# A change to a kernel

A Trainium2 kernel in raw Bass. Each change is traced through the code before it is run; then its result is given, and at the end why.

## The inputs

From the reference program:

~~~python
D_MODEL = 1024
BATCH = 1
SEQ = 512
DEPTH = 1
RET_HEADS = 4
RET_DK = 64
RET_DV = 128
RET_CHUNK = 128
DSA_HEADS = 8
DSA_KV_HEADS = 2
DSA_HD = 64
IDX_HEADS = 8
IDX_HD = 64
TOPK_MAX = 256
Q_BLOCK = 128
N_EXPERTS = 32
TOP_K = 4
D_EXPERT = D_MODEL
SWIGLU_LIMIT = 7.0
SWIGLU_ALPHA = 1.702
MOE_BLOCK = 128
EPS = 1e-6
RET_W = RET_HEADS * RET_DV
DSA_W = DSA_HEADS * DSA_HD
MIX_W = RET_W + DSA_W
IN_SPLITS = (RET_HEADS * RET_DK,
             RET_HEADS * RET_DK,
             RET_W,
             RET_W,
             DSA_HEADS * DSA_HD,
             DSA_KV_HEADS * DSA_HD,
             DSA_KV_HEADS * DSA_HD,
             IDX_HEADS * IDX_HD,
             IDX_HD,
             IDX_HEADS)
IN_COLS = sum(IN_SPLITS)
kernel_name = 'hybrid_retention_dsa_moe_layer'
_drawn_inputs = setup_inputs
def setup_inputs(seed: int = 0) -> dict:
    key = jax.random.key(seed)
    ks = jax.random.split(key, 16)
    f32 = jnp.float32
    def nrm(k, shape, scale):
        return jax.random.normal(k, shape, f32) * scale
    return {
        'x': nrm(ks[0], (BATCH, SEQ, D_MODEL), 1.0),
        'c': nrm(ks[1], (BATCH, D_MODEL), 1.0),
        'ada_w': nrm(ks[2], (DEPTH, D_MODEL, 6 * D_MODEL), 0.5 * D_MODEL ** -0.5),
        'ada_b': nrm(ks[3], (DEPTH, 6 * D_MODEL), 0.02),
        'norm1_g': 1.0 + nrm(ks[4], (DEPTH, D_MODEL), 0.02),
        'w_in': nrm(ks[5], (DEPTH, D_MODEL, IN_COLS), D_MODEL ** -0.5),
        'mix_scale': 1.0 + nrm(ks[6], (DEPTH, MIX_W), 0.02),
        'w_o': nrm(ks[7], (DEPTH, MIX_W, D_MODEL), MIX_W ** -0.5),
        'norm2_g': 1.0 + nrm(ks[8], (DEPTH, D_MODEL), 0.02),
        'router_w': nrm(ks[9], (DEPTH, D_MODEL, N_EXPERTS), D_MODEL ** -0.5),
        'router_b': nrm(ks[10], (DEPTH, N_EXPERTS), 0.01),
        'w_gu': nrm(ks[11], (DEPTH, N_EXPERTS, D_MODEL, 2 * D_EXPERT), D_MODEL ** -0.5),
        'b_gu': nrm(ks[12], (DEPTH, N_EXPERTS, 2 * D_EXPERT), 0.01),
        'w_down': nrm(ks[13], (DEPTH, N_EXPERTS, D_EXPERT, D_MODEL), D_EXPERT ** -0.5),
        'b_down': nrm(ks[14], (DEPTH, N_EXPERTS, D_MODEL), 0.01),
        'final_g': 1.0 + nrm(ks[15], (D_MODEL,), 0.02),
    }
def setup_inputs(seed=0):
    import zlib
    import numpy as np
    out = dict(_drawn_inputs(seed))
    spreads = {}
    factors = {'norm1_g': 3.105,
     'mix_scale': 6.937,
     'norm2_g': 11.527,
     'router_b': 21.462,
     'b_gu': 43.538,
     'b_down': 180.167,
     'final_g': 22.802}
    for name, (base, spread) in spreads.items():
        noise = np.random.default_rng([zlib.crc32(name.encode()), seed]).standard_normal(out[name].shape)
        drawn = base * np.exp(spread * noise) if base else spread * noise
        out[name] = __import__('jax').numpy.asarray(drawn.astype(out[name].dtype))
    for name, factor in factors.items():
        out[name] = (out[name] * factor).astype(out[name].dtype)
    return out
~~~

## The kernel

This version passes the check below. Parts that the changes do not touch are left out, as marked.

~~~python
import math
from contextlib import ExitStack
import numpy as np
import concourse.bass as bass
from concourse import mybir
ALU = mybir.AluOpType
ACT = mybir.ActivationFunctionType
AX = mybir.AxisListType
F32 = mybir.dt.float32
F32R = mybir.dt.float32r
BF16 = mybir.dt.bfloat16
I32 = mybir.dt.int32
U32 = mybir.dt.uint32
P = 128
D = 1024
S = 512
T = S // P
KD = D // P
EPS = 1e-6
RH, RDV = 4, 128
AH, AG, HD = 8, 2, 64
# ... lines 22 to 24 left out
K = 4
# ... lines 26 to 33 left out
LOG_G = [math.log1p(-2.0 ** (-5 - h)) for h in range(RH)]
SLOPE = [2.0 ** (-8.0 * (h + 1) / AH) for h in range(AH)]
# ... lines 36 to 43 left out
PARTS = 4
HALF = SLOT // 2
AHEAD = 4
# ... lines 47 to 54 left out
A_AV = A_AK + 1
A_AQ = A_AV + 1
A_VT = A_AQ + 1
# ... lines 58 to 77 stand in the diff
          w_gu, b_gu, w_down, b_down, final_g, out):
    x = x.rearrange("b s d -> (b s) d")
    out = out.rearrange("b s d -> (b s) d")
    ada_w, w_in, w_o, router_w = ada_w[0], w_in[0], w_o[0], router_w[0]
    w_gu, b_gu, w_down, b_down = w_gu[0], b_gu[0], w_down[0], b_down[0]
    xn2_dram = nc.dram_tensor("xn2_rows", (S, D), F32, kind="Internal").ap()
    g_dram = nc.dram_tensor("g_rows", (2, D), F32, kind="Internal").ap()
    y_dram = nc.dram_tensor("expert_rows", (S * K, D), F32, kind="Internal").ap()
    ctx = ExitStack()
    with ctx:
        def sb(name, shape, dt=F32):
            return ctx.enter_context(nc.sbuf_tensor(name, shape, dt))
        def sem(name):
            return ctx.enter_context(nc.semaphore(name))
        banks = ctx.enter_context(nc.psum_tensor("bank", [P, 4096], F32))
        bank = [banks[:, 512 * i:512 * i + 512] for i in range(8)]
# ... lines 94 to 97 left out
        area_at = nc.sbuf_base - 4 * AREA
        def view(at, *dims):
            n = int(np.prod(dims))
            assert at + n <= AREA, (at, dims)
            v = area[:, at:at + n]
            if len(dims) == 2:
                v = v.rearrange("p (a b) -> p a b", a=dims[0])
            if len(dims) == 3:
                v = v.rearrange("p (a b c) -> p a b c", a=dims[0], b=dims[1])
# ... lines 107 to 113 stand in the diff
        rv = view(5120, T, 512)
        rgs = view(7168, T, 512)
        av = view(9216, T, 128)
        iw = view(9728, T, IH)
        iwT = view(16672, S)[0:IH, :]
        avT = view(7168, S)
        xn = view(3072, T, D)
        h_whole = [view(0 if k < 4 else 7168, 4, S)[:, k % 4, :] for k in range(KD)]
        acc = view(9760, 4096)
# ... lines 123 to 131 stand in the diff
        score = view(16672, 1152)
        SC_AT = [None, 0, 256, 640]
        work = view(17824, 512)
        decay = view(15136, RH, S)
# ... lines 136 to 155 left out
        ident = sb("ident", [P, P])
# ... lines 157 to 160 left out
        after = dist[:, P:2 * P]
# ... lines 162 to 166 left out
        epsc = sb("epsc", [P, 1])
        vecT = sb("vecT", [P, 72])
# ... lines 169 to 173 left out
        a1 = sb("a1", [P, KD])
        a2 = sb("a2", [P, KD])
        ss = sb("ss", [P, 16])
# ... lines 177 to 185 stand in the diff
        idxf = sb("idxf", [P, T * K])
        dgate = sb("dgate", [P, T, K])
# ... lines 188 to 196 left out
        gidx = sb("gidx", [P, 1], U32)
        sidx = sb("sidx", [P, 1], U32)
# ... lines 199 to 204 stand in the diff
        act_hi = nc.alloc_sbuf_tensor_at("act_hi", [P, KD, P], F32R, offset=area_at + 4 * 5632)
        act_lo = nc.alloc_sbuf_tensor_at("act_lo", [P, KD, P], F32R, offset=area_at + 4 * 6656)
        with ExitStack() as first:
            h_lo = first.enter_context(nc.sbuf_tensor("h_lo", [P, KD, S], F32R))
            h_hi = first.enter_context(nc.sbuf_tensor("h_hi", [P, KD, S], F32R))
        ring_more = sb("ring_more", [P, 2 * SLOT])
        with ExitStack() as second:
            hT = second.enter_context(nc.sbuf_tensor("hT", [P, KD, S], F32))
            ro = hT[:, 0:4, :].rearrange("p t (h e) -> p t h e", h=RH)
        x_hi = sb("x_hi", [P, KD, P], F32R)
# ... lines 215 to 232 left out
        rest_scaled, rest_used = sem("rest_scaled"), [sem("rest_used_even"), sem("rest_used_odd")]
        w_hi_ready, w_lo_ready, rg_half = sem("w_hi_ready"), sem("w_lo_ready"), sem("rg_half")
        wo_used = sem("wo_used")
        act_full, act_taken = sem("act_full"), sem("act_taken")
        dve_full, dve_taken = sem("dve_full"), sem("dve_taken")
# ... lines 238 to 245 left out
        decay_raw, decay_ready = sem("decay_raw"), sem("decay_ready")
        g_bias_in, g_stored = sem("g_bias_in"), sem("g_stored")
# ... lines 248 to 255 stand in the diff
        places_ready, places_used = sem("places_ready"), sem("places_used")
        table_in, table_full = sem("table_in"), sem("table_full")
# ... lines 258 to 268 left out
        prod_ready, y_ready = sem("prod_ready"), sem("y_ready")
# ... lines 270 to 289 left out
        QUERY = [A_AQ] + [A_VT + 1 + m for m in range(3)]
# ... lines 291 to 300 left out
        def abank(j):
            return bank[j % 3]
        def hbank(k):
            return bank[1 + k % 7]
        def dbank(j):
            return bank[3] if j == D_RG + T - 1 else bank[4 + j % 3]
        class Opening:
            def __init__(self, i):
                self.i, self.n0 = i, CHUNKS * i
            def at(self, c):
# ... lines 311 to 316 left out
        class Later:
            def __init__(self, i):
                self.i = i
            def at(self, c):
# ... lines 321 to 326 left out
        def rows_of(t):
            rows = ring[:, t * K * D:(t + 1) * K * D] if t < T - 1 else ring_more[:]
# ... lines 329 to 333 left out
        def _(sp):
# ... lines 335 to 341 left out
            def load(n, dst, src):
                sp.dma_start(dst, src).then_inc(landed[n % SLOTS], 16)
# ... lines 344 to 346 left out
            WIN_COLS = [None, 2304, 2560, 2048, None, None, 0, 256, 1024, 1280, 512, 768]
            def slot_free(n):
# ... lines 349 to 351 left out
                elif which == "B":
                    k, half = divmod(LOAD_B.index(n), 2)
# ... lines 354 to 356 left out
            def w_in_load(i, n):
# ... lines 358 to 361 left out
                    load(n, d[:, :, 128:136], win[:, :, 2880:2888])
                elif i in (4, 5):
# ... lines 364 to 370 stand in the diff
                                q.then_inc(landed[n % SLOTS], 16)
                            else:
                                q.then_inc(query_in[i - 4], 16)
                else:
                    at = WIN_COLS[i]
                    load(n, wcols(n), win[:, :, at:at + 256])
            for n, which in enumerate(SEQUENCE):
# ... lines 378 to 384 left out
                elif which == "B":
                    k, half = divmod(LOAD_B.index(n), 2)
# ... lines 387 to 393 left out
            def down_chunk(period, c, q, e):
                s = period.raw_slot(c)
                src = w_down[e, 2 * q * P:(2 * q + 2) * P, :].rearrange("(p k) n -> p k n", k=2)
                sp.dma_start(raw(s).rearrange("p (k n) -> p k n", k=2), src).then_inc(raw_in[s], 16)
            def raw_free(period, c):
                sp.wait_ge(lo_ready, period.at(c) - (SLOTS - 1))
            def opening(i, e):
                period = Opening(i)
                for c in range(GU):
# ... lines 403 to 408 left out
                    elif c == 5:
                        sp.wait_ge(dve_full, D_["o31"] + 1)
# ... lines 411 to 450 left out
        def _(pool):
            steps = [0]
            def done(ins):
                steps[0] += 1
                ins.then_inc(pool_step, 1)
                pool.wait_ge(pool_step, steps[0])
            done(nc.gpsimd.memset(ones[:], 1.0))
            done(nc.gpsimd.memset(epsc[:], EPS))
            done(nc.gpsimd.memset(future[:], 0.0))
            done(nc.gpsimd.affine_select(out=ident[:], in_=ones[:], compare_op=ALU.is_equal, fill=0.0, base=0,
# ... lines 461 to 463 left out
            done(nc.gpsimd.iota(dist[:], pattern=[[1, S]], base=-384, channel_multiplier=-1,
# ... lines 465 to 467 left out
            for b in range(4):
                done(nc.gpsimd.iota(eid[32 * b:32 * b + 32, :], pattern=[[0, 1]], base=0, channel_multiplier=1,
# ... lines 470 to 475 stand in the diff
                pool.wait_ge(rest_scaled, i + 1)
                if k > 0:
                    pool.wait_ge(rest_used[half], k)
                nc.gpsimd.tensor_tensor(o, slot(LOAD_B[n]), o, ALU.add).then_inc(rest_used[half], 1)
# ... lines 480 to 483 left out
            pool.wait_ge(dve_taken, D_RG + T)
            nc.gpsimd.iota(decay[:, RH - 1, :], pattern=[[1, S]], base=0, channel_multiplier=-1,
                           allow_small_or_imprecise_dtypes=True).then_inc(decay_raw, 1)
            for h in range(RH):
# ... lines 488 to 499 left out
            pool.wait_ge(dve_taken, D_GROW + 4)
            pool.dma_start(g_dram.rearrange("(o a) d -> o (a d)", o=1), g_vals).then_inc(g_stored, 16)
# ... lines 502 to 508 stand in the diff
                pool.dma_start(b_raw[32 * j:32 * j + 32, 0:2048], b_gu).then_inc(bias_in, 16)
                pool.dma_start(b_raw[32 * j:32 * j + 32, 2048:3072], b_down).then_inc(bias_in, 16)
# ... lines 511 to 518 left out
            last_token, last_row = pool.to_reg(S - 1), pool.to_reg(S * K - 1)
# ... lines 520 to 523 left out
            def choose_bias(sel, at, ready):
                pool.tensor_copy(sel[:], hot96[:, at].broadcast_to((96, P))).then_inc(ready, 1)
# ... lines 526 to 543 left out
            def store(i, before, now):
                pool.wait_ge(d_bias_used, i)
                choose_bias(sel_d, now, sel_d_ready)
                pool.wait_ge(y_ready, i + 1)
# ... lines 548 to 583 left out
        def _(a):
            steps = [0]
            def done(ins):
                steps[0] += 1
                ins.then_inc(act_step, 1)
                a.wait_ge(act_step, steps[0])
            def copy(dst, src, scale=1.0):
                return nc.scalar.activation(dst, src, ACT.Copy, scale=scale)
            def affine(dst, src, scale, bias):
                return nc.scalar.activation(dst, src, ACT.Identity, scale=scale, bias=bias)
            a.wait_ge(small_in, 16 * 5)
            nc.scalar.activation(csig[:], cs[:], ACT.Sigmoid).then_inc(csig_ready, 1)
            for t in range(T):
# ... lines 597 to 603 stand in the diff
                copy(xn[:, t, :], xs[:, t, :], ri[:, t:t + 1]).then_inc(xn_ready, 1)
            j = A_VEC
            a.wait_ge(act_full, j + 1)
            copy(vecT[:], abank(j)[:, 0:72]).then_inc(act_taken, 1)
            def rest_scale(low, high):
                for n in B_POOL:
                    k, r = n // 2, LOAD_B[n]
                    if low < r < high:
                        a.wait_ge(landed[r % SLOTS], 16 * (r // SLOTS + 1))
                        copy(slot(r), slot(r), sc_c[:, k:k + 1]).then_inc(rest_scaled, 1)
            def w_hi_part(h):
# ... lines 615 to 625 left out
                copy(split_half(w_hi, h), w_half(h)).then_inc(w_hi_ready, 1)
# ... lines 627 to 629 left out
            for k in range(KD):
                j = A_HT + k
                a.wait_ge(act_full, j + 1)
                if k < H_DVE:
                    affine(h_hi[:, k, :], hbank(k)[:], a1[:, k:k + 1], modA[:, k:k + 1]).then_inc(act_taken, 1)
                else:
                    affine(h_whole[k], hbank(k)[:], a1[:, k:k + 1], modA[:, k:k + 1]).then_inc(act_taken, 1)
                    a.wait_ge(act_taken, j + 1)
                    copy(h_hi[:, k, :], h_whole[k]).then_inc(h_hi_ready, 1)
            for h in range(2, AHEAD):
                w_hi_part(h)
            def take(j, dst, scale=1.0, src=None):
                a.wait_ge(act_full, j + 1)
                copy(dst, abank(j)[:] if src is None else src, scale).then_inc(act_taken, 1)
            take(A_IK, ikT)
            w_hi_part(4)
            take(A_IW, iwT, 1.0, abank(A_IW)[0:IH, :])
            w_hi_part(5)
            for m in range(4):
                take(A_IQ + m, iqT[:, m, :])
                w_hi_part(6 + m)
            take(A_IT, iw, W_IDX, abank(A_IT)[:, 0:T * IH].rearrange("p (t h) -> p t h", t=T))
            for n in range(3 * IH):
                t = 1 + n // IH
                a.wait_ge(act_full, A_SC + n + 1)
                if n >= 3:
                    a.wait_ge(rel_added, n - 2)
                nc.scalar.activation(rel[:, n % 3, 0:(t + 1) * P], abank(A_SC + n)[:, 0:(t + 1) * P],
                                     ACT.Relu).then_inc(act_taken, 1)
            take(A_AK, akT)
            w_hi_part(10)
# ... lines 661 to 667 stand in the diff
            for m in range(2):
                take(A_RQ + m, rqT[:, m, :])
                w_hi_part(16 + m)
            for m in range(2):
                take(A_RK + m, rkT[:, m, :], HD ** -0.5)
# ... lines 673 to 676 left out
            def sigmoid_rg(t):
                a.wait_ge(dve_full, D_RG + t + 1)
                if t >= 2:
                    a.wait_ge(dve_taken, D_RG + t - 1)
                nc.scalar.activation(rel[:, t % 2, :], dbank(D_RG + t)[:], ACT.Sigmoid).then_inc(rgsig_ready, 1)
# ... lines 682 to 684 left out
            for c in range(2):
                for t in range(T):
                    take(A_RV + c * T + t, rv[:, t, 256 * c:256 * c + 256], 1.0, abank(A_RV + c * T + t)[:, 0:256])
# ... lines 688 to 690 left out
            for h in range(RH):
                nc.scalar.activation(decay[:, h, :], decay[:, RH - 1, :], ACT.Exp,
                                     scale=LOG_G[h]).then_inc(decay_raw, 1)
            for h in range(RH):
                b = bank[3 + 4 * (h % 2)]
                a.wait_ge(ro_full, h + 1)
                for n in range(T):
# ... lines 698 to 730 stand in the diff
                nc.scalar.activation(rt[:, t:t + 1], ss[:, t:t + 1], ACT.Sqrt, scale=1.0 / D,
                                     bias=epsc[:]).then_inc(rms_root, 1)
                a.wait_ge(rms_inv, 2 + t)
                copy(xn2[:, t, :], xs[:, t, :], ri[:, t:t + 1]).then_inc(xn2_ready, 1)
            def h2(t):
                for half in range(2):
                    j = A_H2 + 2 * t + half
                    a.wait_ge(act_full, j + 1)
                    for q in range(4):
                        k = 4 * half + q
                        last = affine(hT[:, k, t * P:(t + 1) * P], abank(j)[:, q * P:(q + 1) * P], a2[:, k:k + 1],
                                      modB[:, k:k + 1])
                    last.then_inc(act_taken, 1)
# ... lines 744 to 751 left out
            def hi(period, c):
                a.wait_ge(*period.landed(c))
                if period.i is not first or c >= PARTS:
                    a.wait_ge(chunk_used, period.at(c) - (PARTS - 1))
                copy(e_hi[:, c % PARTS, :], raw(period.raw_slot(c))).then_inc(hi_ready, 1)
            def x_parts(i):
                for half in range(2):
# ... lines 759 to 765 left out
                    copy(x_hi[:, 4 * half:4 * half + 4, :], xgT[:, 4 * half:4 * half + 4, :]).then_inc(xhi_ready, 1)
# ... lines 767 to 771 left out
            def sigmoid(i):
                a.wait_ge(gate_ready, i + 1)
                nc.scalar.activation(sg, gc, ACT.Sigmoid, scale=ALPHA).then_inc(sig_ready, 1)
            def rows_out():
                copy(ys, banks[:, 2048:3072]).then_inc(y_ready, 1)
# ... lines 777 to 825 left out
            for t in range(T):
                a.wait_ge(x3_ready, 2 * t + 2)
                done(nc.scalar.activation(rows_of(t)[:, 1, :], xs[:, t, :], ACT.Square, accum_out=ss[:, t:t + 1]))
                nc.scalar.activation(rt[:, t:t + 1], ss[:, t:t + 1], ACT.Sqrt, scale=1.0 / D,
                                     bias=epsc[:]).then_inc(last_root, 1)
        @block.tensor
        def _(pe):
            def free(j):
                if j >= 3:
                    pe.wait_ge(act_taken, j - 2)
            def dfree(j):
                if j >= 3 and j != D_RG + T - 1:
                    pe.wait_ge(dve_taken, j - 2)
# ... lines 839 to 880 left out
            for n in range(3 * IH):
                t, h = 1 + n // IH, n % IH
                j = A_SC + n
                lo = HD * (h % 2)
                free(j)
                pe.matmul(abank(j)[:, 0:(t + 1) * P], iqT[lo:lo + HD, h // 2, t * P:(t + 1) * P],
                          ikT[lo:lo + HD, 0:(t + 1) * P], start=True, stop=True).then_inc(act_full, 1)
# ... lines 888 to 891 left out
            pe.wait_ge(act_taken, A_AV + 1)
            for t in range(T):
                mm = pe.transpose(abank(A_VT)[:, t * P:(t + 1) * P], avT[:, t * P:(t + 1) * P], ident[:])
            mm.then_inc(act_full, 1)
# ... lines 896 to 901 left out
            def by_token(o, h, t):
                pair, rows = slice(h % AHEAD, h % AHEAD + 2), slice(t * P, (t + 1) * P)
# ... lines 904 to 908 left out
            for c in range(2):
                pe.wait_ge(w_lo_ready, 16 + 2 * c + 2)
                for t in range(T):
                    mm = by_token(dbank(D_RG + t)[:, 256 * c:256 * c + 256], 16 + 2 * c, t)
                    if c == 1:
                        mm.then_inc(dve_full, 1)
                if c == 0:
                    mm.then_inc(rg_half, 1)
            for c in range(2):
                pe.wait_ge(w_lo_ready, 20 + 2 * c + 2)
                for t in range(T):
                    j = A_RV + c * T + t
                    free(j)
                    by_token(abank(j)[:, 0:256], 20 + 2 * c, t).then_inc(act_full, 1)
# ... lines 923 to 928 left out
            for n, at in enumerate((0, 512, 3072, 3584)):
                j = D_GROW + n
                dfree(j)
                pe.matmul(dbank(j)[0:1, :], ones[:, 0:1], acc[:, at:at + 512], start=True,
                          stop=True).then_inc(dve_full, 1)
            pe.wait_ge(act_taken, A_RV + 2 * T)
            for h in range(RH):
                lo = HD * (h % 2)
                for m in range(T):
                    j = D_RS + h * T + m
                    dfree(j)
                    pe.matmul(dbank(j)[:, 0:RS_W[m]], rkT[lo:lo + HD, h // 2, m * P:(m + 1) * P],
                              rqT[lo:lo + HD, h // 2, m * P:S], start=True, stop=True).then_inc(dve_full, 1)
                b = bank[3 + 4 * (h % 2)]
                if h >= 2:
                    pe.wait_ge(ro_taken, h - 1)
                elif h == 1:
                    pe.wait_ge(affine_ready, 2)
                pe.wait_ge(dve_taken, D_RS + h * T + T)
                for n in range(T):
                    for m in range(n + 1):
                        at = RS_AT[m] + (n - m) * P
# ... lines 951 to 1002 stand in the diff
                for k in range(KD):
                    n = LOAD_O[k // 2]
# ... lines 1005 to 1007 left out
                    mm = pe.matmul(dbank(j)[:], hT[:, k, t * P:(t + 1) * P], w[:, k % 2, q * 512:(q + 1) * 512],
# ... lines 1009 to 1011 left out
                mm.then_inc(dve_full, 1)
            def turn_rows(t):
                pe.wait_ge(xn2_ready, t + 1)
                for half in range(2):
                    j = A_H2 + 2 * t + half
                    free(j)
                    for q in range(4):
                        at = (4 * half + q) * P
                        mm = pe.transpose(abank(j)[:, q * P:(q + 1) * P], xn2[:, t, at:at + P], ident[:])
                    mm.then_inc(act_full, 1)
            def router_logits(t):
                pe.wait_ge(act_taken, A_H2 + 2 * t + 2)
# ... lines 1024 to 1030 left out
                mm.then_inc(dve_full, 1)
            def counts(t):
# ... lines 1033 to 1038 left out
                mm.then_inc(dve_full, 1)
# ... lines 1040 to 1071 left out
            pe.transpose(bank[1][:, 0:P], tabT, ident[:]).then_inc(table_full, 1)
# ... lines 1073 to 1091 left out
            def gate_up(period):
# ... lines 1093 to 1100 left out
                for c in range(GU):
                    pe.wait_ge(lo_ready, period.at(c) + 1)
                    for b in range(4):
                        cols = slice(b * 512, b * 512 + 512)
                        hi, lo = e_hi[:, c % PARTS, cols], e_lo[c % PARTS][:, cols]
# ... lines 1106 to 1109 left out
            def down(period, c0):
# ... lines 1111 to 1118 left out
                for n in range(DN):
                    c = c0 + n
                    pe.wait_ge(lo_ready, period.at(c) + 1)
                    for k in range(2):
                        kk = 2 * n + k
                        for q in range(2):
                            cols = slice(k * D + q * 512, k * D + q * 512 + 512)
                            hi, lo = e_hi[:, c % PARTS, cols], e_lo[c % PARTS][:, cols]
# ... lines 1127 to 1182 left out
        def _(v):
            steps = [0]
            def done(ins):
                steps[0] += 1
                ins.then_inc(dve_step, 1)
                v.wait_ge(dve_step, steps[0])
            tt, ts, stt = nc.vector.tensor_tensor, nc.vector.tensor_scalar, nc.vector.scalar_tensor_tensor
# ... lines 1190 to 1223 left out
            for k in range(KD):
                if k < H_DVE:
                    v.wait_ge(act_taken, A_HT + k + 1)
                    ts(h_whole[k], hbank(k)[:], a1[:, k:k + 1], modA[:, k:k + 1], ALU.mult,
                       ALU.add).then_inc(h_copied, 1)
# ... lines 1229 to 1231 left out
                tt(h_lo[:, k, :], h_whole[k], h_hi[:, k, :].bitcast(F32), ALU.subtract).then_inc(h_lo_ready, 1)
            for h in range(2, 10):
                w_lo_part(h)
            for n in range(3 * IH):
# ... lines 1236 to 1238 left out
                v.wait_ge(act_taken, A_SC + n + 1)
                stt(out=o, in0=rel[:, n % 3, 0:w], scalar=iw[:, t, h:h + 1],
                    in1=future[:, S - w:S] if h == 0 else o, op0=ALU.mult, op1=ALU.add).then_inc(rel_added, 1)
                v.wait_ge(rel_added, n + 1)
            def lo(period, c):
                v.wait_ge(hi_ready, period.at(c) + 1)
                tt(e_lo[c % PARTS][:], raw(period.raw_slot(c)), e_hi[:, c % PARTS, :].bitcast(F32),
                   ALU.subtract).then_inc(lo_ready, 1)
            def x_rest(i):
                for half in range(2):
                    v.wait_ge(xhi_ready, i * 2 + (half + 1))
                    at = slice(4 * half, 4 * half + 4)
                    tt(x_lo[:, at, :], xgT[:, at, :], x_hi[:, at, :].bitcast(F32), ALU.subtract).then_inc(xlo_ready, 1)
            def act_rest(i):
                for half in range(2):
                    v.wait_ge(ahi_ready, i * 2 + (half - 1))
                    at = slice(4 * half, 4 * half + 4)
                    tt(act_lo[:, at, :], bank[6 + half].rearrange("p (k n) -> p k n", k=4),
                       act_hi[:, at, :].bitcast(F32), ALU.subtract).then_inc(alo_ready, 1)
# ... lines 1258 to 1272 left out
            for t in range(T):
                v.wait_ge(rgsig_ready, t + 1)
                tt(rgs[:, t, :], dbank(D_RG + t)[:], rel[:, t % 2, :], ALU.mult).then_inc(dve_taken, 1)
            v.wait_ge(mod_full, 2)
            done(tt(modB[:], bank[7][:, 0:16], vecT[:, 24:40], ALU.add))
            stt(out=a2[:], in0=modB[:, 8:16], scalar=1.0, in1=vecT[:, 56:64], op0=ALU.add,
                op1=ALU.mult).then_inc(affine_ready, 1)
            v.wait_ge(g_bias_in, 32)
            for n in range(4):
                j = D_GROW + n
                v.wait_ge(dve_full, j + 1)
                tt(g_vals[:, n * 512:(n + 1) * 512], dbank(j)[0:1, :], g_bias[:, n * 512:(n + 1) * 512],
                   ALU.add).then_inc(dve_taken, 1)
            v.wait_ge(decay_ready, RH)
            for h in range(RH):
                if h >= 2:
                    v.wait_ge(ro_full, h - 1)
                for m in range(T):
                    j = D_RS + h * T + m
# ... lines 1292 to 1327 stand in the diff
                o = xs[:, t, q * 512:(q + 1) * 512]
                v.wait_ge(dve_full, j + 1)
                tt(tmp, dbank(j)[:], g_row[:, q * 512:(q + 1) * 512], ALU.mult).then_inc(dve_taken, 1)
                v.wait_ge(dve_taken, j + 1)
                tt(o, o, tmp, ALU.add).then_inc(x2_ready, 1)
                v.wait_ge(x2_ready, 2 * t + q + 1)
            def inverse(t):
                v.wait_ge(rms_root, 2 + t)
                nc.vector.reciprocal(ri[:, t:t + 1], rt[:, t:t + 1]).then_inc(rms_inv, 1)
            def choose(t):
                j = D_[f"l{t}"]
                v.wait_ge(dve_full, j + 1)
                tt(lgt[:, t, :], dbank(j)[:, 0:E], rb[:], ALU.add).then_inc(dve_taken, 1)
                v.wait_ge(dve_taken, j + 1)
# ... lines 1342 to 1347 left out
                nc.vector.tensor_reduce(hot32[:, t, :], o.rearrange("p k e -> p e k"), AX.X,
                                        ALU.add).then_inc(hot_ready, 1)
            def place(t):
                c4 = slice(t * K, (t + 1) * K)
                j = D_[f"c{t}"]
                v.wait_ge(dve_full, j + 1)
                tt(hotC, hot[:, c4, :], dbank(j)[:, 0:E].unsqueeze(1).broadcast_to((P, K, E)),
                   ALU.mult).then_inc(dve_taken, 1)
                v.wait_ge(dve_taken, j + 1)
# ... lines 1357 to 1367 left out
                at = (t % 2) * K
# ... lines 1369 to 1526 left out
~~~

## The check

Each version is built for the chip and then run in the instruction-level simulator with its race detector on. The run must end, and the outputs must be finite and agree with the reference within bounds. A version can fail by a data race, a semaphore race, a deadlock, NaN or inf, wrong values, a read of memory that it has not written, or a refusal by the build. The simulator fills memory that was never written with NaN and refuses most reads of bytes that still belong to an earlier tile.

## Change 1, to the kernel above

~~~diff
--- before.py
+++ after.py
@@ -58,20 +58,21 @@
 A_RQ = A_VT + 4
 A_RK = A_RQ + 2
 A_RV = A_RK + 2
-A_PT = A_RV + 2 * T
-A_MIX = A_PT + T * AH
-A_H2 = A_MIX + KD
+A_MIX = A_RV + 2 * T
+A_H2 = A_MIX + RH
 D_RG = 0
 D_GROW = D_RG + T
 D_RS = D_GROW + 4
-D_QK = D_RS + T * RH
-D_WO = D_QK + T * AH
+D_WO = D_RS + T * RH
 AFTER_MIX = [f"o{t}{q}" for t in range(T - 1) for q in range(2)] + ["l0", "o30", "c0", "l1", "o31"]
 AFTER_MIX += ["c1", "l2", "l3", "c2", "c3"]
 D_ = {name: D_WO + n for n, name in enumerate(AFTER_MIX)}
 W_HALVES = 24
 B_POOL = [n for n in range(2 * KD) if n % 2 or n >= 12]
-RET_FROM = 12
+PAIRS = [(q, 4 + (q ^ 1)) for q in range(4)]
+STEPS = 4 * T
+TURN_LAG, VALUE_LAG = 3, 5
+RET_FROM = 5
 SPLIT_EVERY = 3
 H_DVE = 5
 def build(nc, x, c, ada_w, ada_b, norm1_g, w_in, mix_scale, w_o, norm2_g, router_w, router_b,
@@ -107,7 +108,6 @@
             return v
         iqT = view(0, 4, S)
         rqT, rkT = view(0, 2, S), view(1024, 2, S)
-        att = view(0, T, 512)
         ikT = view(2048, S)
         akT = view(2560, S)
         aqT = view(3072, 4, S)
@@ -123,9 +123,7 @@
         RS_W = [S - P * m for m in range(T)]
         RS_AT = [sum(RS_W[:m]) for m in range(T)]
         rs = view(9760, 2, sum(RS_W))
-        lg = view(9760, 3, S)
-        pr = view(9760 + 1536, 3, S)
-        prT = view(15136, 3, S)
+        pr = view(9760, 4, 2, S)
         NEG_AT = [0, 128, 384, 768]
         neg = view(13856, 1280)
         rel = view(15136, 3, S)
@@ -177,9 +175,10 @@
         rt = sb("rt", [P, 16])
         ri = sb("ri", [P, 16])
         mx8 = sb("mx8", [P, 8])
-        nmax = sb("nmax", [P, 4])
-        psum_ = sb("psum_", [P, AH, T])
-        pinv = sb("pinv", [P, AH, T])
+        nmax = sb("nmax", [P, 4, 2])
+        psum_ = sb("psum_", [P, 4, 2])
+        pinv = sb("pinv", [P, 4, 2])
+        q_scale = sb("q_scale", [P, 4])
         rb = sb("rb", [P, E])
         top8 = sb("top8", [P, T, 8])
         idx8 = sb("idx8", [P, T, 8], U32)
@@ -199,6 +198,7 @@
         with ExitStack() as projecting:
             w_hi = projecting.enter_context(nc.sbuf_tensor("w_hi", [P, AHEAD, HALF], F32R))
             w_lo = projecting.enter_context(nc.sbuf_tensor("w_lo", [P, AHEAD, HALF], F32R))
+        prT = nc.alloc_sbuf_tensor_at("prT", [P, 4, T, S], F32, offset=-(-nc.sbuf_base // 32) * 32)
         e_hi = sb("e_hi", [P, PARTS, SLOT], F32R)
         e_lo_at = [nc.sbuf_base, nc.sbuf_base + 4 * SLOT, area_at, area_at + 4 * SLOT]
         e_lo = [nc.alloc_sbuf_tensor_at(f"e_lo{n}", [P, SLOT], F32R, offset=at) for n, at in enumerate(e_lo_at)]
@@ -248,8 +248,11 @@
         g1_in = sem("g1_in")
         ro_full, ro_taken, ro_summed, ret_ready = (sem("ro_full"), sem("ro_taken"), sem("ro_summed"),
                                                    sem("ret_ready"))
-        nmax_ready, prob_ready, pv_full, pv_taken = (sem("nmax_ready"), sem("prob_ready"),
-                                                     sem("pv_full"), sem("pv_taken"))
+        scales_ready = sem("scales_ready")
+        logits_full, logits_taken, prob_ready = sem("logits_full"), sem("logits_taken"), sem("prob_ready")
+        inv_ready, norm_ready, turned_full = sem("inv_ready"), sem("norm_ready"), sem("turned_full")
+        turned_even, turned_odd = sem("turned_even"), sem("turned_odd")
+        values_full, values_taken = sem("values_full"), sem("values_taken")
         x2_ready, xn2_ready, xn2_stored = sem("x2_ready"), sem("xn2_ready"), sem("xn2_stored")
         router_in = sem("router_in")
         hot_ready = sem("hot_ready")
@@ -364,7 +367,7 @@
                     d = wcols(n)
                     for a in range(2):
                         for b in range(2):
-                            at = 1536 + (4 * b + 2 * (i - 4) + a) * HD
+                            at = 1536 + PAIRS[2 * (i - 4) + a][b] * HD
                             q = sp.dma_start(d[:, :, (2 * a + b) * HD:(2 * a + b + 1) * HD],
                                              win[:, :, at:at + HD])
                             if (a, b) == (1, 1):
@@ -470,6 +473,11 @@
                                     allow_small_or_imprecise_dtypes=True))
             nc.gpsimd.memset(flag[0:32, :], 0.0).then_inc(consts_ready, 1)
             done(nc.gpsimd.memset(acc[:, 2048:4096], 0.0))
+            for m, pair in enumerate(PAIRS):
+                for b, h in enumerate(pair):
+                    nc.gpsimd.memset(q_scale[HD * b:HD * b + HD, m:m + 1],
+                                     HD ** -0.5 / SLOPE[h]).then_inc(scales_ready, 1)
+                    pool.wait_ge(scales_ready, 2 * m + b + 1)
             for i, n in enumerate(B_POOL):
                 k, half = n // 2, n % 2
                 o = acc[:, 2048 * half:2048 * half + 2048]
@@ -502,7 +510,8 @@
             pool.wait_ge(g_stored, 16)
             pool.wait_ge(ro_taken, RH)
             pool.dma_start(g_row, g_dram[0].partition_broadcast(P)).then_inc(g1_in, 16)
-            pool.wait_ge(act_taken, A_MIX + KD)
+            pool.wait_ge(act_taken, A_MIX + RH)
+            pool.wait_ge(values_taken, 4)
             pool.dma_start(rw, router_w.rearrange("(k p) e -> p k e", p=P)).then_inc(router_in, 16)
             pool.dma_start(rb[:], router_b[0].partition_broadcast(P)).then_inc(router_in, 16)
             for j in range(3):
@@ -597,7 +606,7 @@
                 a.wait_ge(x_in[t], 16)
                 done(nc.scalar.activation(xn[:, t, :], xs[:, t, :], ACT.Square, accum_out=ss[:, t:t + 1]))
             a.wait_ge(consts_ready, 1)
-            copy(nmax[:, 0:1], ident[:, 0:1]).then_inc(y_ready, 1)
+            copy(nmax[:, 0, 0:1], ident[:, 0:1]).then_inc(y_ready, 1)
             nc.scalar.activation(rt[:, 0:T], ss[:, 0:T], ACT.Sqrt, scale=1.0 / D, bias=epsc[:]).then_inc(rms_root, 1)
             a.wait_ge(rms_inv, 1)
             for t in range(T):
@@ -661,7 +670,9 @@
             take(A_AV, avT)
             w_hi_part(11)
             for m in range(4):
-                take(QUERY[m], aqT[:, m, :], HD ** -0.5)
+                if m == 0:
+                    a.wait_ge(scales_ready, AH)
+                take(QUERY[m], aqT[:, m, :], q_scale[:, m:m + 1])
                 w_hi_part(12 + m)
                 if m == 0:
                     take(A_VT, av, 1.0, abank(A_VT)[:].rearrange("p (t n) -> p t n", t=T))
@@ -698,33 +709,42 @@
                     done(nc.scalar.activation(sq[:, 0:P], b[:, n * P:(n + 1) * P], ACT.Square,
                                               accum_out=ss[:, n * RH + h:n * RH + h + 1]))
                 copy(ro[:, :, h, :], b[:].rearrange("p (t e) -> p t e", t=T)).then_inc(ro_taken, 1)
-            order = [(t, h) for t in range(T) for h in range(AH)]
-            def probs(n):
-                t, h = order[n]
-                w = (t + 1) * P
-                a.wait_ge(nmax_ready, n + 1)
-                if n >= 3:
-                    a.wait_ge(act_full, A_PT + n - 3 + 1)
-                nc.scalar.activation(pr[:, n % 3, 0:w], lg[:, n % 3, 0:w], ACT.Exp, bias=nmax[:, n % 4:n % 4 + 1],
-                                     accum_out=psum_[:, h, t:t + 1]).then_inc(prob_ready, 1)
-            def turned(n):
-                w = (order[n][0] + 1) * P
-                j = A_PT + n
-                a.wait_ge(act_full, j + 1)
-                if n >= 3:
-                    a.wait_ge(pv_full, n - 2)
-                copy(prT[:, n % 3, 0:w], abank(j)[:, 0:w]).then_inc(act_taken, 1)
-            for n in range(len(order) + 1):
-                if n == RET_FROM - 4:
-                    nc.scalar.activation(rt[:], ss[:], ACT.Sqrt, scale=1.0 / RDV, bias=epsc[:]).then_inc(ro_summed, 1)
-                if n < len(order):
-                    probs(n)
-                if n >= 1:
-                    turned(n - 1)
-            for k in range(KD):
+            def probs(i):
+                w = (i % T + 1) * P
+                for b in range(2):
+                    a.wait_ge(logits_taken, 2 * i + b + 1)
+                    p = pr[:, i % 4, b, 0:w]
+                    nc.scalar.activation(p, p, ACT.Exp, scale=-1.0, bias=nmax[:, i % 4, b:b + 1],
+                                         accum_out=psum_[:, i % 4, b:b + 1]).then_inc(prob_ready, 1)
+            def turned(i):
+                q, t = divmod(i, T)
+                a.wait_ge(turned_full, 2 * i + 1)
+                if q >= 2:
+                    a.wait_ge(values_full, q - 1)
+                copy(prT[:, 2 * (q % 2), 0:t + 1, t * P:(t + 1) * P],
+                     bank[4][:, 0:(t + 1) * P].rearrange("p (m n) -> p m n", n=P)).then_inc(turned_even, 1)
+            def values_out(half):
+                a.wait_ge(values_full, 2 * half + 2)
+                for n in range(2):
+                    k = 4 + 2 * n + half
+                    copy(hT[:, k, :], bank[6 + n][:], vecT[:, 64 + k:65 + k]).then_inc(values_taken, 1)
+            def retention_out(k):
                 j = A_MIX + k
                 a.wait_ge(act_full, j + 1)
                 copy(hT[:, k, :], abank(j)[:], vecT[:, 64 + k:65 + k]).then_inc(act_taken, 1)
+            for i in range(STEPS + VALUE_LAG):
+                if i == RET_FROM - 2:
+                    nc.scalar.activation(rt[:], ss[:], ACT.Sqrt, scale=1.0 / RDV, bias=epsc[:]).then_inc(ro_summed, 1)
+                if i < STEPS:
+                    probs(i)
+                if i == STEPS:
+                    for k in range(RH):
+                        retention_out(k)
+                if TURN_LAG <= i < STEPS + TURN_LAG:
+                    turned(i - TURN_LAG)
+                if i - VALUE_LAG == 2 * T:
+                    values_out(0)
+            values_out(1)
             def normal(t):
                 a.wait_ge(x2_ready, 2 * t + 2)
                 done(nc.scalar.activation(xn2[:, t, :], xs[:, t, :], ACT.Square, accum_out=ss[:, t:t + 1]))
@@ -951,52 +971,59 @@
                         mm = pe.matmul(b[:, n * P:(n + 1) * P], rs[:, h % 2, at:at + P],
                                        rv[:, m, h * P:(h + 1) * P], start=(m == 0), stop=(m == n))
                 mm.then_inc(ro_full, 1)
-            order = [(t, h) for t in range(T) for h in range(AH)]
-            def logits(n):
-                t, h = order[n]
-                lo = HD * (h // 4)
-                dfree(D_QK + n)
-                pe.matmul(dbank(D_QK + n)[:, 0:(t + 1) * P], aqT[lo:lo + HD, h % 4, t * P:(t + 1) * P],
-                          akT[lo:lo + HD, 0:(t + 1) * P], start=True, stop=True).then_inc(dve_full, 1)
-            def turn_probs(n):
-                t, h = order[n]
-                free(A_PT + n)
-                pe.wait_ge(prob_ready, n + 1)
-                for m in range(t + 1):
-                    mm = pe.transpose(abank(A_PT + n)[:, m * P:(m + 1) * P], pr[:, n % 3, m * P:(m + 1) * P],
-                                      ident[:])
-                mm.then_inc(act_full, 1)
-            def values(n):
-                t, h = order[n]
-                if h == 0 and t >= 2:
-                    pe.wait_ge(pv_taken, t - 1)
-                if n == 0:
-                    pe.wait_ge(ro_taken, RH)
-                pe.wait_ge(act_taken, A_PT + n + 1)
-                g = h // 4
-                for m in range(t + 1):
-                    mm = pe.matmul(bank[3 + 4 * (t % 2)][:, h * HD:(h + 1) * HD], prT[:, n % 3, m * P:(m + 1) * P],
-                                   av[:, m, g * HD:(g + 1) * HD], start=(m == 0), stop=(m == t))
-                mm.then_inc(pv_full, 1)
-            for n in range(len(order) + 4):
-                if n < len(order):
-                    logits(n)
-                if 2 <= n < len(order) + 2:
-                    turn_probs(n - 2)
-                if n >= 4:
-                    values(n - 4)
-            for k in range(KD):
+            def logits(i):
+                q, t = divmod(i, T)
+                for b in range(2):
+                    u = 2 * i + b
+                    if u >= 4:
+                        pe.wait_ge(logits_taken, u - 3)
+                    lo = HD * b
+                    pe.matmul(bank[u % 4][:, 0:(t + 1) * P], aqT[lo:lo + HD, q, t * P:(t + 1) * P],
+                              akT[lo:lo + HD, 0:(t + 1) * P], start=True, stop=True).then_inc(logits_full, 1)
+            def turn_probs(i):
+                t = i % T
+                for b, taken in enumerate((turned_even, turned_odd)):
+                    pe.wait_ge(norm_ready, 2 * i + b + 1)
+                    if i > 0:
+                        pe.wait_ge(taken, i)
+                    for m in range(t + 1):
+                        mm = pe.transpose(bank[4 + b][:, m * P:(m + 1) * P], pr[:, i % 4, b, m * P:(m + 1) * P],
+                                          ident[:])
+                    mm.then_inc(turned_full, 1)
+            def values(q):
+                pe.wait_ge(turned_even, T * q + T)
+                pe.wait_ge(turned_odd, T * q + T)
+                if q == 2:
+                    pe.wait_ge(values_taken, 2)
+                for m in range(T):
+                    for b, h in enumerate(PAIRS[q]):
+                        at = HD * (h % 2)
+                        mm = pe.matmul(bank[6 + b][at:at + HD, m * P:S], av[:, m, b * HD:(b + 1) * HD],
+                                       prT[:, 2 * (q % 2) + b, m, m * P:S], start=(m == 0), stop=(m == T - 1))
+                mm.then_inc(values_full, 1)
+            def turn_retention(k):
                 j = A_MIX + k
                 free(j)
-                if k == 0:
+                for t in range(T):
+                    mm = pe.transpose(abank(j)[:, t * P:(t + 1) * P], rgs[:, t, k * P:(k + 1) * P], ident[:])
+                mm.then_inc(act_full, 1)
+            pe.wait_ge(act_taken, A_RV + 2 * T)
+            pe.wait_ge(ro_taken, RH)
+            pe.wait_ge(dve_taken, D_RS + T * RH)
+            for i in range(STEPS + VALUE_LAG):
+                if i < STEPS:
+                    logits(i)
+                if i == STEPS:
+                    pe.wait_ge(logits_taken, 2 * STEPS)
                     pe.wait_ge(ret_ready, T * RH)
-                if k == 4:
-                    pe.wait_ge(pv_taken, T)
-                for t in range(T):
-                    src = rgs[:, t, k * P:(k + 1) * P] if k < 4 else att[:, t, (k - 4) * P:(k - 3) * P]
-                    mm = pe.transpose(abank(j)[:, t * P:(t + 1) * P], src, ident[:])
-                mm.then_inc(act_full, 1)
-            pe.wait_ge(act_taken, A_MIX + KD)
+                    for k in range(RH):
+                        turn_retention(k)
+                if TURN_LAG <= i < STEPS + TURN_LAG:
+                    turn_probs(i - TURN_LAG)
+                if i >= VALUE_LAG and (i - VALUE_LAG) % T == T - 1:
+                    values((i - VALUE_LAG) // T)
+            pe.wait_ge(act_taken, A_MIX + RH)
+            pe.wait_ge(values_taken, 4)
             def mixed(t, q):
                 j = D_[f"o{t}{q}"]
                 dfree(j)
@@ -1292,36 +1319,50 @@
                     v.wait_ge(dve_full, j + 1)
                     tt(rs[:, h % 2, RS_AT[m]:RS_AT[m] + RS_W[m]], dbank(j)[:, 0:RS_W[m]],
                        decay[:, h, 0:RS_W[m]], ALU.mult).then_inc(dve_taken, 1)
-            order = [(t, h) for t in range(T) for h in range(AH)]
-            def rows(t):
-                v.wait_ge(prob_ready, AH * (t + 1))
-                done(nc.vector.reciprocal(pinv[:, :, t:t + 1], psum_[:, :, t:t + 1]))
-                v.wait_ge(pv_full, AH * (t + 1))
-                tt(att[:, t, :].rearrange("p (h d) -> p h d", h=AH),
-                   bank[3 + 4 * (t % 2)][:].rearrange("p (h d) -> p h d", h=AH),
-                   pinv[:, :, t:t + 1].broadcast_to((P, AH, HD)), ALU.mult).then_inc(pv_taken, 1)
+            def biased(i):
+                q, t = divmod(i, T)
+                w = (t + 1) * P
+                if i >= 4:
+                    v.wait_ge(turned_full, 2 * i - 6)
+                for b, h in enumerate(PAIRS[q]):
+                    u = 2 * i + b
+                    v.wait_ge(logits_full, u + 1)
+                    nc.vector.tensor_tensor_reduce(out=pr[:, i % 4, b, 0:w], in0=bank[u % 4][:, 0:w],
+                                                   in1=neg[:, NEG_AT[t]:NEG_AT[t] + w], scale=-SLOPE[h], scalar=3.0e38,
+                                                   op0=ALU.add, op1=ALU.min,
+                                                   accum_out=nmax[:, i % 4, b:b + 1]).then_inc(logits_taken, 1)
+            def normalised(i):
+                w = (i % T + 1) * P
+                v.wait_ge(prob_ready, 2 * i + 2)
+                nc.vector.reciprocal(pinv[:, i % 4, :], psum_[:, i % 4, :]).then_inc(inv_ready, 1)
+                v.wait_ge(inv_ready, i + 1)
+                for b in range(2):
+                    p = pr[:, i % 4, b, 0:w]
+                    ts(p, p, pinv[:, i % 4, b:b + 1], None, ALU.mult).then_inc(norm_ready, 1)
+            def turned(i):
+                q, t = divmod(i, T)
+                v.wait_ge(turned_full, 2 * i + 2)
+                if q >= 2:
+                    v.wait_ge(values_full, q - 1)
+                nc.vector.tensor_copy(prT[:, 2 * (q % 2) + 1, 0:t + 1, t * P:(t + 1) * P],
+                                      bank[5][:, 0:(t + 1) * P].rearrange("p (m n) -> p m n",
+                                                                          n=P)).then_inc(turned_odd, 1)
             v.wait_ge(ro_full, RH)
-            for n, (t, h) in enumerate(order):
-                w = (t + 1) * P
-                v.wait_ge(dve_full, D_QK + n + 1)
-                if n >= 3:
-                    v.wait_ge(prob_ready, n - 2)
-                stt(out=lg[:, n % 3, 0:w], in0=neg[:, NEG_AT[t]:NEG_AT[t] + w], scalar=SLOPE[h],
-                    in1=dbank(D_QK + n)[:, 0:w], op0=ALU.mult, op1=ALU.add).then_inc(dve_taken, 1)
-                v.wait_ge(dve_taken, D_QK + n + 1)
-                nc.vector.tensor_reduce(nmax[:, n % 4:n % 4 + 1], lg[:, n % 3, 0:w], AX.X, ALU.max,
-                                        negate=True).then_inc(nmax_ready, 1)
-                if n == RET_FROM:
+            for i in range(STEPS + TURN_LAG):
+                if i < STEPS:
+                    biased(i)
+                if i == RET_FROM:
                     v.wait_ge(ro_summed, 1)
                     done(nc.vector.reciprocal(ri[:], rt[:]))
-                for r in range(2 * (n - RET_FROM), 2 * (n - RET_FROM) + 2):
+                for r in range(2 * (i - RET_FROM), 2 * (i - RET_FROM) + 2):
                     if 0 <= r < T * RH:
                         o = rgs[:, r // RH, (r % RH) * P:(r % RH + 1) * P]
                         stt(out=o, in0=ro[:, r // RH, r % RH, :], scalar=ri[:, r:r + 1], in1=o,
                             op0=ALU.mult, op1=ALU.mult).then_inc(ret_ready, 1)
-                if h == 4 and t >= 1:
-                    rows(t - 1)
-            rows(T - 1)
+                if 1 <= i < STEPS + 1:
+                    normalised(i - 1)
+                if i >= TURN_LAG:
+                    turned(i - TURN_LAG)
             v.wait_ge(g1_in, 16)
             def residual(t, q):
                 j = D_[f"o{t}{q}"]
~~~

### Trace

1. The hunks in order:
   - Constants: the `A_PT` and `D_QK` ranges go, `A_MIX` spans RH, and PAIRS, STEPS=16, the lags and RET_FROM=5 come in.
   - `att` goes, and `pr` becomes view(9760,4,2,512).
   - `nmax`, `psum_`, `pinv` become [P,4,2], and `q_scale` is new.
   - `prT` moves to a fixed offset over the freed w_hi/w_lo space.
   - New semaphores.
   - SP query columns follow PAIRS.
   - Pool writes `q_scale`, and its later waits change.
   - ACT changes the dummy copy, the query scale and the attention loop.
   - PE changes logits (banks 0-3), turns (4, 5), values (6, 7) and retention turns (0-2).
   - DVE changes biased, normalised and turned.

2. Counter numbering. ACT drains end at A_RV+2T, and that is now A_MIX. `retention_out` gives four `act_taken` increments, so A_H2=A_MIX+4 matches. On DVE, D_RS+16 is D_WO, and the attention loop no longer touches `dve_full` or `dve_taken`. The counts stay contiguous. Left-out lines that might name removed constants cannot be judged.

3. Head mapping. PAIRS = (0,5),(1,4),(2,7),(3,6). SP puts head PAIRS[2(i-4)+a][b] at column (2a+b)*64, so aqT[:,m] holds pair m with group b on rows 64b. `akT[lo:lo+HD]` at lo=64b is KV group b, and heads 4-7 are group 1. `q_scale[HD*b:..., m]` uses the same pair. Pool increments 8 times and ACT waits for `AH`=8 before the first query drain. The Pool memsets stand before any wait of the B_POOL loop, so no cycle forms. The mapping holds.

4. Arithmetic. Old logits were neg*slope + qk/8. Is the new sign right? q is scaled by 1/(8*slope); `op0=ALU.add` and `scale=-SLOPE[h]` give -(logit). The minimum over that, started at 3.0e38, is -max. ACT forms exp(-out + nmax) = exp(logit - max). Slopes are 2^-(h+1), exact powers of two, so scaling loses nothing. One operand is PSUM and one SBUF, within the Vector rule of the PSUM page in the Trainium skill. The Trainium skill does not say more of this fused form; its call carries both ops, the scale and the accumulator. Read so, it gives the old softmax.

5. Space in the area. `pr` takes 8*512=4096 floats, 9760..13856, ending where `neg` starts. `rs` (to 12320) and `acc` overlap it. DVE waits `ro_full` RH before the first `biased`, which ends PE's reads of rs, and the D_GROW matmuls that read acc come earlier on PE. The old lg/pr stopped at 12832; does g_row lie in 12832..13856? Its line is left out, so nothing printed puts it there.

6. `prT` is 4*4*512*4 = 32768 bytes. w_hi and w_lo are 4*1024*4 = 16384 each, together 32768, and e_hi is 4*2048*4 = 32768 at the same place. First write: ACT `turned(0)` at trip 3, after draining A_RV, so PE is done with w_hi and w_lo. DVE's write follows `turned_full`, which PE raises after those matmuls. Last read: values(3). ACT's `hi` comes after `values_out(1)`, which waits `values_full` 4. e_lo follows `hi_ready`. A rounding overhang of under 32 bytes is covered by the same order.

7. Logits banks. PE waits `act_taken` A_RV+2T (banks 0-2), `ro_taken` RH (3, 7) and `dve_taken` D_RS+16 (4, 5, 6). u=0..3 fill banks 0-3. u=4 waits `logits_taken` 1, u=17 waits 14, and u=31 waits 28. Each is the drain of u-4, the same bank. No collision.

8. `pr` slots. biased(4) waits `turned_full` 2, both turns of step 0; biased(15) waits 24, the turns of step 11. Is psum_ slot 0 overwritten before its reciprocal? probs(4) waits `logits_taken` 9, raised by biased(4) after turned_full 2, itself after `norm_ready` 2 and the reciprocal. nmax and pinv follow the same chain. Within normalised, `inv_ready` stands between reciprocal and scalar use, as the Vector page's read-after-write warning requires.

9. Turns. turn_probs(i) waits norm_ready 2i+1, then 2i+2, and the previous drain: `taken` ≥ i. ACT reads bank 4 at `turned_full` 2i+1, which is the b=0 increment, and DVE reads bank 5 at 2i+2. PE is the only producer and its matmuls complete in order. Banks 4 and 5 are safe.

10. prT slots and coverage. Pair 2 writes slots 0 and 1 after values_full 1; pair 3 writes slots 2 and 3 after values_full 2. values(q) reads m with columns m*128..512, so blocks t≥m; turned wrote m≤t for every t. No unwritten byte is read. The wait turned_even and turned_odd ≥ 4q+4 covers all four t.

11. Values. Pair 0 writes bank 6 rows 0-63 (head 0) and bank 7 rows 64-127 (head 5). Pair 1 writes bank 6 rows 64-127 (head 1) and bank 7 rows 0-63 (head 4). Bank 6 is thus heads 0,1 → k=4, and bank 7 heads 4,5 → k=6, as `k = 4 + 2*n + half` says. half=1 gives 5 and 7. start at m=0 covers all 512 columns; by the PSUM page it clears only its own quadrants, so the other 64 rows survive. values(2) waits `values_taken` 2. The accumulation is right.

12. Deadlock by trip. PE trip 8: values(0) needs turned 0..3, done at trip 6. PE trip 12: values(1). ACT trip 13: values_out(0) needs values_full 2. PE trip 16: `logits_taken` 32 and `ret_ready` 16; ret_ready grows by two on DVE trips 5..12. `ro_summed` comes at ACT trip 3. turn_retention(3) waits `act_taken` A_MIX+1, from retention_out(0) at ACT trip 16, whose predecessors need only PE trip 15. values(2) follows at PE trip 16, values(3) at 20. DVE turned(i-3) needs PE trip i, which needs DVE trip i-1. All terminate.

13. hT. Chunks 0-3 alias `ro`; PE waits ret_ready 16 before the transposes, so ACT's overwrite follows DVE's reads. Chunks 4-7 overlay h_hi space whose PE reads ended by A_RV. `mixed` waits act_taken A_MIX+4 and values_taken 4, covering all chunks and bank 6; banks 4 and 5 were closed by the turned waits of values(3). Pool's router load has the same two waits.

14. Weighing. The riskiest new access is prT over w_hi/w_lo and e_hi; it is closed by the A_RV drains at the front and `a.wait_ge(values_full, 2 * half + 2)` behind. Next is the fused reduction, consistent with the old softmax. What remains lies in left-out lines, mainly g_row's place. No printed line fails, so the forecast is a pass.

Verdict before the run: it passes the check (chance of passing: 83 in 100).

### Result

The version passed the check. It also gave the right result on a Trainium2 chip.

## Why change 1 passed

A near version failed with a data race:

~~~text
RaceCondition: Serialization hazard (Pool instruction with Q7 core 0 writing SBUF partitions 64-79 then Pool instruction with Q7 core 4 writing SBUF partitions 64-79): the earlier instruction is Pool instruction #26 and engine Pool is only synchronized with Pool instructions through #18 when the current instruction issues; two Q7 cores both reading, or both writing, the same 16 SBUF partitions at the same time can corrupt data and hang the Pool engine (seen on trn2 hardware). Make the Pool engine wait for the earlier instruction's completion before it issues the current one.
Earlier instruction:
[cut]
~~~

From that version to this one:

~~~diff
--- before.py
+++ after.py
@@ -199,4 +199,5 @@
             w_hi = projecting.enter_context(nc.sbuf_tensor("w_hi", [P, AHEAD, HALF], F32R))
             w_lo = projecting.enter_context(nc.sbuf_tensor("w_lo", [P, AHEAD, HALF], F32R))
+        prT = nc.alloc_sbuf_tensor_at("prT", [P, 4, T, S], F32, offset=-(-nc.sbuf_base // 32) * 32)
         e_hi = sb("e_hi", [P, PARTS, SLOT], F32R)
         e_lo_at = [nc.sbuf_base, nc.sbuf_base + 4 * SLOT, area_at, area_at + 4 * SLOT]
@@ -207,6 +208,4 @@
             h_lo = first.enter_context(nc.sbuf_tensor("h_lo", [P, KD, S], F32R))
             h_hi = first.enter_context(nc.sbuf_tensor("h_hi", [P, KD, S], F32R))
-        prT_at = nc.sbuf_base
-        prT = nc.alloc_sbuf_tensor_at("prT", [P, 4, T, S], F32, offset=prT_at)
         ring_more = sb("ring_more", [P, 2 * SLOT])
         with ExitStack() as second:
@@ -479,4 +478,5 @@
                     nc.gpsimd.memset(q_scale[HD * b:HD * b + HD, m:m + 1],
                                      HD ** -0.5 / SLOPE[h]).then_inc(scales_ready, 1)
+                    pool.wait_ge(scales_ready, 2 * m + b + 1)
             for i, n in enumerate(B_POOL):
                 k, half = n // 2, n % 2
@@ -729,4 +729,8 @@
                     k = 4 + 2 * n + half
                     copy(hT[:, k, :], bank[6 + n][:], vecT[:, 64 + k:65 + k]).then_inc(values_taken, 1)
+            def retention_out(k):
+                j = A_MIX + k
+                a.wait_ge(act_full, j + 1)
+                copy(hT[:, k, :], abank(j)[:], vecT[:, 64 + k:65 + k]).then_inc(act_taken, 1)
             for i in range(STEPS + VALUE_LAG):
                 if i == RET_FROM - 2:
@@ -734,12 +738,11 @@
                 if i < STEPS:
                     probs(i)
+                if i == STEPS:
+                    for k in range(RH):
+                        retention_out(k)
                 if TURN_LAG <= i < STEPS + TURN_LAG:
                     turned(i - TURN_LAG)
                 if i - VALUE_LAG == 2 * T:
                     values_out(0)
-            for k in range(RH):
-                j = A_MIX + k
-                a.wait_ge(act_full, j + 1)
-                copy(hT[:, k, :], abank(j)[:], vecT[:, 64 + k:65 + k]).then_inc(act_taken, 1)
             values_out(1)
             def normal(t):
~~~

The easiest break is on Pool. Each `nc.gpsimd.memset(q_scale[HD * b:HD * b + HD, m:m + 1], ...)` with b=1 starts at partition 64. Q7 cores are counted from the operand's start, so core 0 writes partitions 64-79. The B_POOL `tensor_tensor` into `acc` has no partition slice and starts at 0, so core 4 writes 64-79.

The near version differs here by lacking `pool.wait_ge(scales_ready, 2 * m + b + 1)`. Pool was synchronised through #18, and eight memsets follow the `done` memset of `acc`. If that one is #18, #26 is the last memset (m=3, b=1). The later instruction is then likely the first B_POOL add; the visible message does not name it. That add has n=1 and k=0, so it skips `rest_used`; its printed wait, on `rest_scaled`, is raised by ACT copies and does not wait for that memset.

With the line, Pool waits for 1 to 8 in turn, and the value 8 comes only when #26 has completed. The deciding rule comes from the message: two cores may not write the same 16 partitions unordered. The GPSIMD page adds that consecutive Pool instructions are no barrier. The memsets themselves are new; in the unchanged kernel the printed sliced `eid` iotas go through `done`, which waits after each. The version's chip run gave the right result. The near version on a chip: not run.

The trace in hindsight. The forecast was right. Steps 7 to 13 did most to support it: bank reuse, `pr` and `prT` slots, and trip order, and their counts agree with the printed loops. 

The trace missed the Pool hazard. Step 3 saw the eight `q_scale` memsets but tested only their pair mapping, the count of 8 and a cycle; it did not ask about start partition 64 or the wait after each. Step 14 named `prT` as riskiest instead. Step 5 left g_row's place to unprinted lines, and the sizes in step 6 rest on the unprinted SLOT. The passing run shows no harmful overlap there in this build.

To carry over. When a change adds Pool compute instructions whose operand starts at a partition other than 0, list which Q7 core touches each group of 16 partitions there and in the next Pool instructions, and find the Pool wait on completion between any two whose cores differ.
